# A change to a kernel

A Trainium2 kernel in Tile. Each change is traced through the code before it is run; then its result is given, and at the end why.

## The inputs

From the reference program:

~~~python
D_MODEL = 1024
BATCH = 1
SEQ = 256
DEPTH = 2
CHUNK = 64
EPS = 1e-6
CONV_CH = D_MODEL // 2
CONV_WIDTH = 31
GLA_HEADS = 4
GLA_DK = D_MODEL // 16
GLA_DV = D_MODEL // 8
GLA_GATE_RANK = 16
GLA_GATE_TAU = 16.0
FOX_HEADS = 16
FOX_HD = D_MODEL // FOX_HEADS
Q_BLOCK = 128
PEER_HEADS = 8
PEER_NKEYS = 128
PEER_N = PEER_NKEYS * PEER_NKEYS
PEER_QDIM = 256
PEER_TOPK = 16
PEER_TOKEN_BLOCK = 128
EVEN_IN = 2 * CONV_CH + 2 * GLA_HEADS * GLA_DK + 2 * GLA_HEADS * GLA_DV + GLA_GATE_RANK
ODD_IN = 3 * FOX_HEADS * FOX_HD + FOX_HEADS
DEPTH_2 = 1
N_Q_HEADS = 8
N_KV_HEADS = 2
HEAD_DIM = 64
Q_GROUP = N_Q_HEADS // N_KV_HEADS
ATT_WIDTH = N_Q_HEADS * HEAD_DIM
KV_WIDTH = N_KV_HEADS * HEAD_DIM
WINDOW = 128
ATT_BLOCK = 128
SGU_WIDTH = D_MODEL // 2
SGU_GROUPS = 8
SGU_GROUP_DIM = SGU_WIDTH // SGU_GROUPS
SGU_CHUNK = 128
N_BRANCHES = 2
IN_WIDTH = ATT_WIDTH + 2 * KV_WIDTH + 2 * SGU_WIDTH + N_BRANCHES * D_MODEL
D_FF = 256 * ((8 * D_MODEL // 3 + 255) // 256)
def setup_inputs(seed=0):
    out = dict(first_inputs(seed))
    for name, value in second_inputs(seed + 1).items():
        if name != "x":
            out[name + "_2"] = value
    return out
def setup_inputs(seed=0):
    import zlib
    import numpy as np
    out = dict(_drawn_inputs(seed))
    spreads = {}
    factors = {'ev_conv_ln_b': 4.533,
     'ev_gate_b': 2.918,
     'od_q_norm_g': 4.445,
     'od_k_norm_g': 4.658,
     'ffn_norm': 3.79,
     'q_norm_2': 8.0,
     'k_norm_2': 8.0,
     'sinks_2': 115.264,
     'sgu_norm_2': 5.371,
     'conv_b_2': 4.786,
     'b_s_2': 3.157,
     'ffn_norm_2': 2.836}
    for name, (base, spread) in spreads.items():
        noise = np.random.default_rng([zlib.crc32(name.encode()), seed]).standard_normal(out[name].shape)
        drawn = base * np.exp(spread * noise) if base else spread * noise
        out[name] = jnp.asarray(drawn.astype(out[name].dtype))
    for name, factor in factors.items():
        out[name] = (out[name] * factor).astype(out[name].dtype)
    return out
~~~

## The kernel

This version passes the check below. Parts that the changes do not touch are left out, as marked.

~~~python
from collections import deque
from contextlib import ExitStack
import numpy as np
import concourse.bass as bass
import concourse.tile as tile
from concourse import mybir
from concourse._compat import with_exitstack
F32 = mybir.dt.float32
F32R = mybir.dt.float32r
BF16 = mybir.dt.bfloat16
I32 = mybir.dt.int32
U32 = mybir.dt.uint32
AF = mybir.ActivationFunctionType
OP = mybir.AluOpType
AX = mybir.AxisListType
PSUM = bass.MemoryType.PSUM
P = 128
S = 256
D = 1024
KD = 8
EPS = 1e-6
NEG = -1e30
NFF = 22
NUP = 44
CONVW = 31
NCAND = 50
NCH = 128
# ... lines 28 to 33 stand in the diff
def _blk_t(w):
    c = w.shape[1] // P
    return w.reshape(KD, P, c, P).transpose(2, 1, 0, 3).reshape(c, P, KD * P)
def _layout_cols():
    names = [("ev_norm", 8), ("od_norm", 8), ("ffn0", 8), ("ffn1", 8), ("mix2", 8), ("ffn2", 8),
             ("convw", 4 * CONVW), ("convb", 4), ("lng", 4), ("lnb", 4), ("glag", 1),
             ("odq", 1), ("odk", 1), ("q2", 1), ("k2", 1), ("sinks", 8),
             ("cw2", 3 * NUP), ("cb2", NUP), ("fgb", 16)]
    off, at = {}, 0
    for n, w in names:
        off[n] = (at, w)
        at += w
# ... lines 46 to 53 left out
def _constants():
    i = np.arange(P)
    ident = np.eye(P, dtype=np.float32)
    ones = np.ones((P, P), np.float32)
    bd64 = (i[:, None] // 64 == i[None, :] // 64).astype(np.float32)
    upper = (i[:, None] <= i[None, :]).astype(np.float32)
    tri64 = upper * bd64 / 16.0
# ... lines 61 to 63 left out
    for half in LEVELS:
        blk = i // (2 * half)
        second = (i // half) % 2
        lm.append(((blk[:, None] == blk[None, :]) & (second[:, None] == 0) & (second[None, :] == 1)))
    lm.append(i[:, None] == i[None, :])
    lmask = np.stack(lm, 1).astype(np.float32).reshape(P, 7 * P)
# ... lines 70 to 78 left out
    return {
        "c_base": np.concatenate([ident, ones, bd64, upper, tri64, iota, causal], 1).astype(np.float32),
        "c_lmask": lmask,
# ... lines 82 to 84 left out
def _pairs():
    out = []
    for a in range(16):
        for b in range(16):
            if (a + 1) * (b + 1) <= 16:
                out.append((a, b))
    return out
assert len(_pairs()) == NCAND
def host_layout(v):
    v = {k: np.asarray(x) for k, x in v.items()}
    o = dict(_constants())
    o["xT"] = v["x"][0].reshape(S, KD, P).transpose(2, 1, 0)
# ... lines 97 to 99 left out
    parts = {
        "ev_norm": _cols(v["ev_norm_mix"][0]), "od_norm": _cols(v["od_norm_mix"][0]),
        "ffn0": _cols(v["ffn_norm"][0]), "ffn1": _cols(v["ffn_norm"][1]),
        "mix2": _cols(v["mix_norm_2"][0]), "ffn2": _cols(v["ffn_norm_2"][0]),
        "convw": v["ev_conv_w"][0].reshape(CONVW, 4, P).transpose(2, 1, 0).reshape(P, 4 * CONVW),
        "convb": _cols(v["ev_conv_b"][0]), "lng": _cols(v["ev_conv_ln_g"][0]),
        "lnb": _cols(v["ev_conv_ln_b"][0]), "glag": _cols(v["ev_gla_norm_g"][0]),
# ... lines 107 to 113 left out
    o["gw2"] = np.concatenate([v["ev_gate_w2"][0], v["ev_gate_b"]], 0)
# ... lines 115 to 118 left out
    o["glrw"] = w[:, 2560:2576].reshape(KD, P, 16).transpose(1, 0, 2).reshape(P, KD * 16)
# ... lines 120 to 126 left out
    o["fzw"] = w[:, 3072:3088].reshape(KD, P, 16).transpose(1, 0, 2).reshape(P, KD * 16)
    o["s_odd"] = np.concatenate([
        w[:, 2048:3072].reshape(KD, P, D), _blk_t(w[:, 0:1024]), _blk_t(w[:, 1024:2048]),
        _blk_t(v["od_w_out"][0])])
    for l in range(2):
        o[f"s_wq{l}"] = _blk_t(v["peer_wq"][l])
        o[f"keys{l}"] = v["peer_keys"][l].reshape(16, P, P).transpose(2, 0, 1).reshape(P, 16 * P)
        o[f"s_u{l}"] = v["peer_u"][l].reshape(P, P, KD, P).transpose(1, 3, 2, 0).reshape(NCH, P, D)
# ... lines 135 to 137 left out
    half = lambda m: m.reshape(4, P, 4, 2, P).transpose(2, 1, 3, 0, 4).reshape(4, P, D)
    ga, gb = _blk_t(w[:, 1792:2816]), _blk_t(w[:, 2816:3840])
    o["s_mix2"] = np.concatenate([
        _blk_t(w[:, 512:640]), _blk_t(w[:, 640:768]), nat(w[:, 1280:1792]), _blk_t(w[:, 0:512][:, hp]),
        _blk_t(w[:, 768:1280]), ga, gb,
        half(v["w_oa_2"][0][hp]), half(v["w_ob_2"][0]), _blk_t(v["w_out_2"][0])])
    up = _blk_t(v["w_up_2"][0])
    o["s_up"] = np.stack([up[:NFF], up[NFF:]], 1).reshape(NUP, P, D)
    o["s_down"] = (v["w_down_2"][0].reshape(NFF, P, KD, P).transpose(2, 0, 1, 3)
# ... lines 147 to 150 left out
class Background:
    def __init__(self):
        self.q = deque()
        self.credit = 0.0
    def add(self, gen):
        self.q.append(gen)
    def _one(self):
        try:
            return next(self.q[0])
        except StopIteration:
            self.q.popleft()
            return 0.0
    def run(self, ns):
        if not self.q:
            self.credit = 0.0
            return
        self.credit += ns
        while self.q and self.credit > 0:
            self.credit -= self._one()
    def drain(self):
# ... lines 171 to 176 stand in the diff
        self.raw_n, self.parts_n, self.look = raw, parts, look
        self.raws, self.split = deque(), deque()
        self.i_dma = self.i_split = self.i_use = 0
        self.n = len(aps)
    def _dma(self):
        t = self.pool.tile([P, D], F32, tag="w_raw", name="w_raw", bufs=self.raw_n)
        self.nc.sync.dma_start(t, self.aps[self.i_dma])
        self.raws.append(t)
        self.i_dma += 1
    def _split(self):
        nc = self.nc
        while self.i_dma < min(self.n, self.i_split + self.raw_n):
            self._dma()
        raw = self.raws.popleft()
        hi = self.pool.tile([P, D], F32R, tag="w_hi", name="w_hi", bufs=self.parts_n)
        lo = self.pool.tile([P, D], F32R, tag="w_lo", name="w_lo", bufs=self.parts_n)
        nc.scalar.activation(hi, raw, AF.Copy)
        nc.vector.tensor_sub(lo, raw, hi.bitcast(F32))
        self.split.append((hi, lo))
        self.i_split += 1
    def prime(self):
        while self.i_split < min(self.n, self.i_use + self.look):
            self._split()
    def get(self):
        self.i_use += 1
        while self.i_split < min(self.n, self.i_use + self.look):
# ... lines 203 to 205 left out
def body(ctx: ExitStack, tc: tile.TileContext, a, out, phases=(0, 6)):
    nc = tc.nc
    ctx.enter_context(tc.manual_schedule())
    base = ctx.enter_context(tc.tile_pool(name="base", bufs=1))
    ring = ctx.enter_context(tc.tile_pool(name="ring", bufs=1))
    psum = ctx.enter_context(tc.tile_pool(name="psum", bufs=1, space=PSUM))
    def pj(name="pj"):
        return psum.tile([P, 512], F32, tag="pj", name=name, bufs=2)
    def pa(name="pa"):
        return psum.tile([P, 512], F32, tag="pa", name=name, bufs=2)
    def acc(i, name="acc"):
        return psum.tile([P, 512], F32, tag=f"acc{i}", name=f"{name}{i}")
    xT = base.tile([P, KD, S], F32, name="xT")
    cols = base.tile([P, NCOLS], F32, name="cols")
    cb = base.tile([P, 7 * P], F32, name="cb")
    epst = base.tile([P, 1], F32, name="epst")
    nc.sync.dma_start(xT, a["xT"])
    nc.gpsimd.dma_start(cb, a["c_base"])
    nc.gpsimd.dma_start(cols, a["colp"])
    scr = base.tile([P, 1], F32, name="scr")
    nc.vector.memset(epst, EPS)
    ident, ones, bd64, upper, tri64, iota, causal = [cb[:, i * P:(i + 1) * P] for i in range(7)]
    def col(name, i=0, n=1):
        at, w = COLS[name]
        assert i + n <= w
        return cols[:, at + i:at + i + n]
    aps = []
    for name, n in STREAM:
        for i in range(n):
# ... lines 235 to 241 stand in the diff
        mm(o, l[0], r[0], start, False)
        mm(o, l[0], r[1], False, False)
        mm(o, l[1], r[0], False, stop)
    def split_to(hi, lo, src):
        nc.scalar.activation(hi, src, AF.Copy)
        nc.vector.tensor_sub(lo, src, hi.bitcast(F32))
    def new_h(pool):
        return (pool.tile([P, KD, S], F32R, name="h_hi", tag="h_hi"),
                pool.tile([P, KD, S], F32R, name="h_lo", tag="h_lo"))
    def preload(func):
        nc.scalar.activation(scr, epst, func)
    def bcast_rows(o, src):
        nc.tensor.transpose(o, src.to_broadcast([P, P]), ident)
    def norm_h(pool, gain, room=None):
        h = new_h(pool)
        if room is None:
            room = pool.tile([P, 4, S], F32, name="n_room")
        ps = pa("n_ps")
        for k in range(KD):
            sq = room[:, k % 2]
            nc.scalar.activation(sq, xT[:, k], AF.Square)
            for tb in range(2):
                mm(ps[:, tb:tb + 1], sq[:, tb * P:(tb + 1) * P], ones[:, 0:1], k == 0 and tb == 0, k == KD - 1)
        rs = base.tile([P, 2], F32, name="n_rs", tag="n_rs")
        nc.scalar.activation(rs, ps[:, 0:2], AF.Sqrt, bias=epst, scale=1.0 / D)
        nc.vector.reciprocal(rs, rs)
        rb = pa("n_rb")
        for tb in range(2):
            bcast_rows(rb[:, tb * P:(tb + 1) * P], rs[:, tb:tb + 1])
        for k in range(KD):
            t = room[:, 2 + k % 2]
# ... lines 273 to 284 stand in the diff
            mm3(o, wk, [t[:, k] for t in h], k == 0, k == KD - 1)
    def residual(n, ps):
        nc.vector.tensor_add(xT[:, n], xT[:, n], ps)
    def even():
# ... lines 289 to 359 stand in the diff
                    k = 2 * j + kk
# ... lines 361 to 485 stand in the diff
            tp = es.enter_context(tc.tile_pool(name=f"pe_t{l}", bufs=2))
            X = sp.tile([P, NCH, S], F32, name="X")
            NT = 12
            tail = X.rearrange("p c t -> p (c t)")
            cur = [NCH * S]
            def carve(n):
                cur[0] -= n
                return tail[:, cur[0]:cur[0] + n]
            qT = carve(16 * S).rearrange("p (b t) -> p b t", b=16)
            keys = carve(16 * P)
            sc = carve(32 * P).rearrange("p (b t n) -> p b t n", b=16, t=2)
            sc2 = [carve(P) for _ in range(2)]
# ... lines 498 to 514 left out
            h = norm_h(sp, f"ffn{l}", room=X[:, 0:4])
            routed = sp.tile([P, 4, S], F32, name="routed")
            e1T, ne1T, e2T, gT = [routed[:, i] for i in range(4)]
            def topk(b, tb):
                e, hd = b % 2, b // 2
                s, s2 = sc[:, b, tb], sc2[tb]
                vv, ii = v16[:, tb, e, hd], iu[:, tb, e, hd]
# ... lines 522 to 524 left out
                yield 600
                nc.vector.max_index(ii[:, 0:8], vv[:, 0:8], s)
                nc.vector.max_index(ii[:, 8:16], vv[:, 8:16], s2)
                yield 400
            def route():
                nc.vector.tensor_copy(i16.rearrange("p t e h r -> p (t e h r)"),
                                      iu.rearrange("p t e h r -> p (t e h r)"))
                nc.vector.tensor_scalar(i16[:, :, 0].rearrange("p t h r -> p t (h r)"),
                                        i16[:, :, 0].rearrange("p t h r -> p t (h r)"), 128.0, None, op0=OP.mult)
                yield 600
                for src, dst in ((v16, cand), (i16, pay)):
                    for tb in range(2):
                        d = dst[:, tb * 8:(tb + 1) * 8]
                        at = 0
                        for r in range(5):
                            nb = 16 // (r + 1)
                            nc.vector.tensor_add(d[:, :, at:at + nb], src[:, tb, 1, :, 0:nb],
                                                 src[:, tb, 0, :, r:r + 1].to_broadcast([P, 8, nb]))
                            at += nb
                        for r in range(5, 8):
                            nc.vector.tensor_add(d[:, :, at:at + 2], src[:, tb, 1, :, 0:2],
                                                 src[:, tb, 0, :, r:r + 1].to_broadcast([P, 8, 2]))
                            at += 2
                        nc.vector.tensor_add(d[:, :, at:at + 8], src[:, tb, 0, :, 8:16],
                                             src[:, tb, 1, :, 0:1].to_broadcast([P, 8, 8]))
                        assert at + 8 == NCAND
                        yield 1200
                for g in range(16):
# ... lines 553 to 558 left out
                    yield 650
                nc.vector.tensor_copy(pf, pu)
                for g in range(16):
                    eq = eqt[g % 2]
                    nc.vector.tensor_tensor(eq, iota[:, 0:NCAND].unsqueeze(1).to_broadcast([P, 16, NCAND]),
                                            pf[:, g].unsqueeze(2).to_broadcast([P, 16, NCAND]), op=OP.is_equal)
                    nc.vector.tensor_tensor(eq, eq, pay[:, g].unsqueeze(1).to_broadcast([P, 16, NCAND]), op=OP.mult)
                    nc.vector.tensor_reduce(ef[:, g], eq, axis=AX.X, op=OP.add)
                    yield 2700
                nc.vector.tensor_copy(gsum, gv[:, :, 0])
                nc.vector.tensor_sub(gv, gv, gsum.unsqueeze(2).to_broadcast([P, 16, 16]))
                nc.scalar.activation(gv, gv, AF.Exp)
                nc.vector.tensor_reduce(gsum, gv, axis=AX.X, op=OP.add)
                nc.vector.reciprocal(gsum, gsum)
                nc.vector.tensor_mul(gv, gv, gsum.unsqueeze(2).to_broadcast([P, 16, 16]))
                yield 1200
                ef2 = ef.rearrange("p g r -> p (g r)")
                nc.vector.tensor_copy(ei, ef2)
                nc.vector.tensor_single_scalar(ei, ei, 7, op=OP.arith_shift_right)
                nc.vector.tensor_copy(e1, ei)
                nc.vector.scalar_tensor_tensor(e2, e1, -128.0, ef2, op0=OP.mult, op1=OP.add)
                yield 900
                gv2 = gv.rearrange("p g r -> p (g r)")
                for src, dst in ((e1, e1T), (e2, e2T), (gv2, gT)):
                    ps = pa("rt")
                    for tb in range(2):
                        nc.tensor.transpose(ps[:, tb * P:(tb + 1) * P], src[:, tb * P:(tb + 1) * P], ident)
# ... lines 586 to 662 left out
            bg.drain()
# ... lines 664 to 684 left out
    def odd():
        with ExitStack() as es:
            sp = es.enter_context(tc.tile_pool(name="od", bufs=1))
            tp = es.enter_context(tc.tile_pool(name="od_t", bufs=2))
# ... lines 689 to 703 left out
            zab = sp.tile([P, 2, 16], F32, name="fzab")
# ... lines 705 to 708 left out
            f2 = lambda t: t.rearrange("p a b -> p (a b)")
            nc.vector.scalar_tensor_tensor(f2(lf), f2(z), 0.0, f2(zab), op0=OP.min, op1=OP.subtract)
            va = [acc(i, "va") for i in range(4)]
            vn = sp.tile([P, 2, D], F32, name="vn")
# ... lines 713 to 733 left out
            sq = sp.tile([P, 16, S], F32, name="qk_sq")
# ... lines 735 to 739 left out
            for b in range(0, 16, 2):
                ps = pa("qn_ps")
                mm(ps, bd64, sq[:, b:b + 2].rearrange("p a b -> p (a b)"), True, True)
                nc.scalar.activation(sq[:, b:b + 2].rearrange("p a b -> p (a b)"), ps, AF.Sqrt,
                                     bias=epst, scale=1.0 / 64)
# ... lines 745 to 750 left out
            for b in range(8):
                po = acc(2 + b % 2, "po")
                for e in range(2):
                    hd = 2 * b + e
                    pr = slice(e * 64, (e + 1) * 64)
# ... lines 756 to 790 left out
    def mix2():
        with ExitStack() as es:
            sp = es.enter_context(tc.tile_pool(name="m2", bufs=1))
            tp = es.enter_context(tc.tile_pool(name="m2_t", bufs=2))
# ... lines 795 to 805 left out
            f2 = lambda t: t.rearrange("p a b -> p (a b)")
            qk = sp.tile([P, 5, S], F32, name="qk")
            sq = sp.tile([P, 5, S], F32, name="qk_sq")
# ... lines 809 to 813 left out
            vn = sp.tile([P, 2, P], F32, name="vn")
# ... lines 815 to 822 left out
            for j in range(4):
                w = st.get()
                for kk in range(2):
                    k = 2 * j + kk
                    for tb in range(2):
                        hk = [t[:, k, tb * P:(tb + 1) * P] for t in h]
                        mm3(va[tb], hk, [t[:, kk * 512:(kk + 1) * 512] for t in w], k == 0, k == KD - 1)
            for b in range(4):
                ps = pj("q_ps")
                proj_t(h, ps[:, :S])
                nc.vector.tensor_copy(qk[:, b], ps[:, :S])
                nc.scalar.activation(sq[:, b], qk[:, b], AF.Square)
# ... lines 835 to 837 left out
            for b in range(4):
                ps = pj("su_ps")
                proj_t(h, ps[:, :S])
                nc.scalar.activation(su[:, b], ps[:, :S], AF.Gelu_apprx_tanh)
            ssq = sp.tile([P, 2], F32, name="ssq")
            for tb in range(2):
                t = tp.tile([P, 512], F32, name="svsq", tag="t512")
                nc.scalar.activation(t, sv[:, tb], AF.Square, accum_out=ssq[:, tb:tb + 1])
            nc.scalar.activation(ssq, ssq, AF.Sqrt, bias=epst, scale=1.0 / 512)
            for b0, n in ((0, 2), (2, 2), (4, 1)):
                ps = pa("qn_ps")
                mm(ps[:, :n * S], bd64, f2(sq[:, b0:b0 + n]), True, True)
                nc.scalar.activation(f2(sq[:, b0:b0 + n]), ps[:, :n * S], AF.Sqrt, bias=epst, scale=1.0 / 64)
            nc.vector.reciprocal(sq, sq)
            for b in range(5):
                nc.vector.scalar_tensor_tensor(qk[:, b], qk[:, b], col("q2" if b < 4 else "k2"), sq[:, b],
                                               op0=OP.mult, op1=OP.mult)
            nc.vector.tensor_scalar(qk[:, 0:4], qk[:, 0:4], 0.125, None, op0=OP.mult)
            nc.vector.reciprocal(ssq, ssq)
            for tb in range(2):
                nc.vector.scalar_tensor_tensor(sv[:, tb], sv[:, tb], ssq[:, tb:tb + 1], sgug,
                                               op0=OP.mult, op1=OP.mult)
# ... lines 860 to 862 left out
            for p in range(4):
                ps = pa("mx_ps")
                for e in range(2):
                    g = 2 * p + e
                    o = ps[e * 64:(e + 1) * 64]
                    for tb in range(2):
                        mm(o[:, tb * P:(tb + 1) * P], sv[:, tb, g * 64:(g + 1) * 64], wsT[:, g], tb == 0, False)
                        mm(o[:, tb * P:(tb + 1) * P], ones[0:1, 0:64], bs[:, g], False, True)
                nc.vector.tensor_mul(ys[:, p], ps[:, :S], su[:, p])
                split_to(yg[0][:, p], yg[1][:, p], ys[:, p])
            def attend(b):
                po = acc(2 + b % 2, "po")
                for e in range(2):
                    hd = b + 4 * e
                    pr = slice(e * 64, (e + 1) * 64)
                    lg = acc(e, "lg")
                    lt = [lg[:, 0:P], lg[:, P:P + S]]
                    for tb in range(2):
                        n = (tb + 1) * P
                        mm(lt[tb], qk[pr, b, tb * P:(tb + 1) * P], qk[pr, 4, 0:n], tb == 0, False)
                        mm(lt[tb], ident, alibi[:, hd, S - n:S], False, True)
                    mx = tp.tile([P, 6], F32, name="mx", tag="mx", bufs=4)
                    pb = tp.tile([P, 3, P], F32, name="pb", tag="pb", bufs=3)
                    for tb in range(2):
                        pbt = pb[:, 0] if tb == 0 else pb[:, 1:3].rearrange("p a b -> p (a b)")
                        nc.vector.tensor_reduce(mx[:, tb:tb + 1], lt[tb], axis=AX.X, op=OP.max)
                        nc.vector.tensor_scalar(mx[:, tb:tb + 1], mx[:, tb:tb + 1], col("sinks", hd), -1.0,
                                                op0=OP.max, op1=OP.mult)
                        nc.scalar.activation(pbt, lt[tb], AF.Exp, bias=mx[:, tb:tb + 1],
                                             accum_out=mx[:, 2 + tb:3 + tb])
                        nc.scalar.activation(mx[:, 4 + tb:5 + tb], mx[:, tb:tb + 1], AF.Exp, bias=col("sinks", hd))
                    nc.vector.tensor_add(mx[:, 2:4], mx[:, 2:4], mx[:, 4:6])
                    nc.vector.reciprocal(mx[:, 2:4], mx[:, 2:4])
                    for tb in range(2):
                        pbt = pb[:, 0] if tb == 0 else pb[:, 1:3].rearrange("p a b -> p (a b)")
                        nc.vector.tensor_scalar(pbt, pbt, mx[:, 2 + tb:3 + tb], None, op0=OP.mult)
                    pt = pa("pt")
                    for j in range(3):
                        nc.tensor.transpose(pt[:, j * P:(j + 1) * P], pb[:, j], ident)
                    pts = tp.tile([P, 3, P], F32, name="pts", tag="pts", bufs=3)
                    nc.vector.tensor_copy(pts.rearrange("p a b -> p (a b)"), pt[:, :3 * P])
                    hv = slice(e * 64, (e + 1) * 64)
                    mm(po[pr, 0:P], vn[:, 0, hv], pts[:, 0], True, True)
                    mm(po[pr, P:S], vn[:, 0, hv], pts[:, 1], False, False)
                    mm(po[pr, P:S], vn[:, 1, hv], pts[:, 2], False, True)
                split_to(ya[0][:, b], ya[1][:, b], po[:, :S])
            gt = sp.tile([P, 16, S], F32, name="gt")
            for b in range(16):
                ps = pj("g_ps")
                proj_t(h, ps[:, :S])
                nc.vector.tensor_copy(gt[:, b], ps[:, :S])
                if b % 4 == 3:
                    attend(b // 4)
            for i in range(4):
                nc.scalar.activation(f2(gt[:, 4 * i:4 * i + 4]), f2(gt[:, 4 * i:4 * i + 4]), AF.Sigmoid)
            for nm, y in (("a", ya), ("b", yg)):
                for j in range(4):
                    w = st.get()
# ... lines 921 to 927 stand in the diff
                            nc.vector.tensor_mul(gt[:, 8 + n], gt[:, 8 + n], ps[:, :S])
                            nc.vector.tensor_add(gt[:, n], gt[:, n], gt[:, 8 + n])
                            split_to(h[0][:, n], h[1][:, n], gt[:, n])
            for n in range(KD):
                ps = pj("wo")
                proj_t(h, ps[:, :S])
                residual(n, ps[:, :S])
    def mlp():
        with ExitStack() as es:
            sp = es.enter_context(tc.tile_pool(name="ml", bufs=1))
            tp = es.enter_context(tc.tile_pool(name="ml_t", bufs=2))
            h = norm_h(sp, "ffn2")
            m = (sp.tile([P, NFF, S], F32R, name="m_hi"), sp.tile([P, NFF, S], F32R, name="m_lo"))
            def conv(ps, b):
                z = tp.tile([P, S], F32, name="z", tag="z", bufs=4)
                w = lambda j: col("cw2", 3 * b + j)
                nc.scalar.activation(z, ps[:, :S], AF.Identity, scale=w(2), bias=col("cb2", b))
                for j in (1, 0):
                    s = 2 - j
                    nc.vector.scalar_tensor_tensor(z[:, s:], ps[:, :S - s], w(j), z[:, s:], op0=OP.mult, op1=OP.add)
                return z
            for i in range(NFF):
                zz = []
                for e in range(2):
                    ps = pj("up")
                    proj_t(h, ps[:, :S])
                    zz.append(conv(ps, i + e * NFF))
                sg = tp.tile([P, S], F32, name="sg", tag="sg")
                nc.scalar.activation(sg, zz[0], AF.Silu)
                nc.vector.tensor_mul(sg, sg, zz[1])
                split_to(m[0][:, i], m[1][:, i], sg)
            w = None
            for n in range(KD):
                ps = pj("dn")
                for i in range(NFF):
# ... lines 963 to 965 left out
                    mm3(ps[:, :S], [t[:, (f % 8) * P:(f % 8 + 1) * P] for t in w], [t[:, i] for t in m],
                        i == 0, i == NFF - 1)
                residual(n, ps[:, :S])
# ... lines 969 to 975 left out
def kernel(**inputs):
# ... lines 977 to 981 left out
    out = nc.dram_tensor("out_xT", (P, KD, S), F32, kind="ExternalOutput").ap()
# ... lines 983 to 987 left out
~~~

## The check

Each version is built for the chip and then run in the instruction-level simulator with its race detector on. The run must end, and the outputs must be finite and agree with the reference within bounds. A version can fail by a data race, a semaphore race, a deadlock, NaN or inf, wrong values, a read of memory that it has not written, or a refusal by the build. The simulator fills memory that was never written with NaN and refuses most reads of bytes that still belong to an earlier tile. Tile gives a tile its slot at its first write; tiles of one tag take their slots in the order in which the code first writes them, while other ready work may be reordered; a deadlock over slots is found when the kernel is built.

## Change 1, to the kernel above

~~~diff
--- before.py
+++ after.py
@@ -28,6 +28,8 @@
 LEVELS = (32, 16, 8, 4, 2, 1)
 ACT_HOT = 3
 G_COST = 1500
+E_SLACK = 1500
+CONV_PE = 8
 U_SLACK = 1500
 def _cols(v):
     return np.asarray(v).reshape(-1, P).T
@@ -171,6 +173,16 @@
         while self.q:
             self._one()
         self.credit = 0.0
+class Flow:
+    def __init__(self):
+        self.active = []
+    def add(self, gen):
+        self.active.append(gen)
+    def step(self):
+        self.active = [g for g in self.active if next(g, self) is not self]
+    def drain(self):
+        while self.active:
+            self.step()
 class Stream:
     def __init__(self, nc, pool, aps, raw, parts, look):
         self.nc, self.pool, self.aps = nc, pool, aps
@@ -235,7 +247,7 @@
             aps.append(a[name][i])
     st = Stream(nc, ring, aps, raw=3, parts=3, look=2)
     bg = Background()
-    hw = {}
+    flow = Flow()
     def mm(o, l, r, start, stop):
         nc.tensor.matmul(o, l, r, start=start, stop=stop, skip_group_check=True)
     def mm3(o, l, r, start, stop):
@@ -273,12 +285,19 @@
             nc.vector.scalar_tensor_tensor(t, xT[:, k], col(gain, k), rb[:, :S], op0=OP.mult, op1=OP.mult)
             split_to(h[0][:, k], h[1][:, k], t)
         return h
-    def proj_t(h, o, nk=KD, start=True, stop=True, w=None, w_off=0):
+    def proj_t(h, o, ks=tuple(range(KD)), w=None, w_off=0):
         if w is None:
             w = st.get()
-        for k in range(nk):
+        for k in ks:
             wk = [t[:, w_off + k * P:w_off + (k + 1) * P] for t in w]
-            mm3(o, wk, [t[:, k] for t in h], start and k == 0, stop and k == nk - 1)
+            mm3(o, wk, [t[:, k] for t in h], k == ks[0], k == ks[-1])
+    def out_proj(y, ks=tuple(range(KD))):
+        for n in range(KD):
+            ps = pj("wo")
+            proj_t(y, ps[:, :S], ks)
+            residual(n, ps[:, :S])
+            if n == KD - 3:
+                preload(AF.Sqrt)
     def proj_small(h, w, o, m):
         for k in range(KD):
             wk = [t[:, k * m:(k + 1) * m] for t in w]
@@ -289,71 +308,132 @@
         with ExitStack() as es:
             sp = es.enter_context(tc.tile_pool(name="ev", bufs=1))
             tp = es.enter_context(tc.tile_pool(name="ev_t", bufs=2))
-            h = norm_h(sp, "ev_norm")
             gw = sp.tile([P, KD * 16], F32, name="glrw")
             gw2 = sp.tile([17, S], F32, name="gw2")
             lmask = sp.tile([P, 7, P], F32, name="lmask")
             nc.gpsimd.dma_start(gw, a["glrw"])
             nc.gpsimd.dma_start(gw2, a["gw2"])
             nc.gpsimd.dma_start(lmask, a["c_lmask"].rearrange("p (l t) -> p l t", l=7))
-            gws = (sp.tile([P, KD * 16], F32R, name="gws_h"), sp.tile([P, KD * 16], F32R, name="gws_l"))
-            split_to(gws[0], gws[1], gw)
+            h = norm_h(sp, "ev_norm")
+            f2 = lambda t: t.rearrange("p a b -> p (a b)")
             y = (sp.tile([P, KD, S], F32R, name="y_hi"), sp.tile([P, KD, S], F32R, name="y_lo"))
-            glr = sp.tile([17, S], F32, name="glr")
-            nc.vector.memset(glr, 1.0)
-            ps = pa("glr_ps")
-            proj_small(h, gws, ps[:16, :S], 16)
-            nc.scalar.activation(glr[:16], ps[:16, :S], AF.Copy)
-            la = sp.tile([P, 2, S], F32, name="la")
-            ps = pa("z_ps")
-            for tb in range(2):
-                mm(ps[:, tb * S:(tb + 1) * S], glr[:, tb * P:(tb + 1) * P], gw2, tb == 0, tb == 1)
-            zab = tp.tile([P, 512], F32, name="zab", tag="t512")
-            nc.scalar.activation(zab, ps, AF.Abs)
-            nc.scalar.activation(zab, zab, AF.Exp, scale=-1.0)
-            nc.scalar.activation(zab, zab, AF.Ln, bias=1.0)
-            nc.vector.scalar_tensor_tensor(la.rearrange("p a b -> p (a b)"), ps, 0.0, zab,
-                                           op0=OP.min, op1=OP.subtract)
-            bT = sp.tile([P, 2, S], F32, name="bT")
-            ps = pa("b_ps")
-            for p in range(2):
-                for tb in range(2):
-                    mm(ps[:, p * S + tb * P:p * S + (tb + 1) * P], la[:, tb, p * P:(p + 1) * P], tri64,
-                       p + tb == 0, p + tb == 2)
-            nc.vector.tensor_copy(bT.rearrange("p a b -> p (a b)"), ps)
             ub = sp.tile([P, 4, 30 + S], F32, name="ub")
             yc = sp.tile([P, 4, S], F32, name="yc")
             nc.vector.memset(ub[:, :, 0:30], 0.0)
-            def conv(c):
-                nc.vector.tensor_scalar(yc[:, c], ub[:, c, 0:S], col("convw", c * CONVW), col("convb", c),
-                                        op0=OP.mult, op1=OP.add)
-                yield 250
-                for j in range(1, CONVW):
+            kT = sp.tile([P, 2, S], F32, name="kT")
+            qT = sp.tile([P, 2, S], F32, name="qT")
+            bT = sp.tile([P, 2, S], F32, name="bT")
+            vn = sp.tile([P, 2, 512], F32, name="vn")
+            sr = sp.tile([P, 4, S], F32, name="sr")
+            eb = sp.tile([P, 2, S], F32, name="eb")
+            qe = sp.tile([P, 2, S], F32, name="qe")
+            kd = sp.tile([P, 2, S], F32, name="kd")
+            kdn = sp.tile([P, 2, S], F32, name="kdn")
+            stt = sp.tile([P, 2, 3, P], F32, name="state")
+            zs = [sp.tile([P, 2, S], F32, name=f"z{half}") for half in LEVELS]
+            def decays():
+                gws = (sp.tile([P, KD * 16], F32R, name="gws_h"), sp.tile([P, KD * 16], F32R, name="gws_l"))
+                split_to(gws[0], gws[1], gw)
+                yield
+                glr = sp.tile([17, S], F32, name="glr")
+                nc.vector.memset(glr, 1.0)
+                ps = pa("glr_ps")
+                proj_small(h, gws, ps[:16, :S], 16)
+                yield
+                nc.scalar.activation(glr[:16], ps[:16, :S], AF.Copy)
+                yield
+                la = sp.tile([P, 2, S], F32, name="la")
+                ps = pa("z_ps")
+                for tb in range(2):
+                    mm(ps[:, tb * S:(tb + 1) * S], glr[:, tb * P:(tb + 1) * P], gw2, tb == 0, tb == 1)
+                yield
+                zab = tp.tile([P, 512], F32, name="zab", tag="t512")
+                nc.scalar.activation(zab, ps, AF.Abs)
+                nc.scalar.activation(zab, zab, AF.Exp, scale=-1.0)
+                nc.scalar.activation(zab, zab, AF.Ln, bias=1.0)
+                nc.vector.scalar_tensor_tensor(f2(la), ps, 0.0, zab, op0=OP.min, op1=OP.subtract)
+                yield
+                ps = pa("b_ps")
+                for p in range(2):
+                    for tb in range(2):
+                        mm(ps[:, p * S + tb * P:p * S + (tb + 1) * P], la[:, tb, p * P:(p + 1) * P], tri64,
+                           p + tb == 0, p + tb == 2)
+                yield
+                nc.vector.tensor_copy(f2(bT), ps)
+                yield
+            def conv(c, pe):
+                nc.vector.tensor_scalar(yc[:, c], pe, col("convb", c), None, op0=OP.add)
+                yield 400
+                for j in range(CONV_PE, CONVW):
                     nc.vector.scalar_tensor_tensor(yc[:, c], ub[:, c, j:j + S], col("convw", c * CONVW + j),
                                                    yc[:, c], op0=OP.mult, op1=OP.add)
-                    yield 340
+                    yield 400
+            def conv_pe(c, pe):
+                for j in range(CONV_PE):
+                    dg = tp.tile([P, P], F32, name="dg", tag="dg", bufs=4)
+                    nc.scalar.activation(dg, ident, AF.Copy, scale=col("convw", c * CONVW + j))
+                    mm(pe, dg, ub[:, c, j:j + S], j == 0 and c % 2 == 0, j == CONV_PE - 1)
+                    if j % 2:
+                        yield
+                bg.add(conv(c, pe))
+            flow.add(decays())
+            pe = [acc(2, "pe"), acc(3, "pe")]
             for c in range(4):
                 pv = pj("aval")
                 proj_t(h, pv[:, :S])
+                flow.step()
+                bg.run(E_SLACK)
                 pg = pj("agate")
                 proj_t(h, pg[:, :S])
                 sg = tp.tile([P, S], F32, name="sg", tag="t256")
                 nc.scalar.activation(sg, pg[:, :S], AF.Sigmoid)
                 nc.vector.tensor_mul(ub[:, c, 30:], pv[:, :S], sg)
-                bg.add(conv(c))
-                bg.run(2400)
-            kq = []
-            for n in range(2):
-                t = sp.tile([P, 2, S], F32, name=f"kq{n}")
+                flow.add(conv_pe(c, pe[c // 2][:, (c % 2) * S:(c % 2 + 1) * S]))
+                flow.step()
+                bg.run(E_SLACK)
+            for t, scale in ((kT, 1.0), (qT, 0.125)):
                 for p in range(2):
                     ps = pj("kq")
                     proj_t(h, ps[:, :S])
-                    nc.scalar.activation(t[:, p], ps[:, :S], AF.Copy, scale=(1.0, 0.125)[n])
-                    bg.run(1200)
-                kq.append(t)
-            kT, qT = kq
+                    nc.scalar.activation(t[:, p], ps[:, :S], AF.Copy, scale=scale)
+                    flow.step()
+                    bg.run(E_SLACK)
+            flow.drain()
+            def levels():
+                nc.scalar.activation(f2(eb), f2(bT), AF.Exp)
+                b4 = f2(bT).rearrange("p (c t) -> p c t", t=64)
+                nc.vector.tensor_sub(f2(kd).rearrange("p (c t) -> p c t", t=64),
+                                     b4[:, :, 63:64].to_broadcast([P, 8, 64]), b4)
+                nc.scalar.activation(f2(kd), f2(kd), AF.Exp)
+                nc.vector.tensor_mul(f2(qe), f2(qT), f2(eb))
+                nc.vector.tensor_mul(f2(kd), f2(kd), f2(kT))
+                yield
+                ps = pa("kd_ps")
+                for tb in range(2):
+                    for p in range(2):
+                        nc.tensor.transpose(ps[:, tb * S + p * P:tb * S + (p + 1) * P],
+                                            kd[:, p, tb * P:(tb + 1) * P], ident)
+                nc.scalar.activation(f2(kdn), ps, AF.Copy)
+                v4 = lambda t, half: f2(t).rearrange("p (b s t) -> p b s t", s=2, t=half)
+                for half, z in zip(LEVELS, zs):
+                    nb = 512 // (2 * half)
+                    bb = f2(bT).rearrange("p (b t) -> p b t", t=2 * half)
+                    nc.vector.tensor_sub(f2(z).rearrange("p (b t) -> p b t", t=2 * half), bb,
+                                         bb[:, :, half - 1:half].to_broadcast([P, nb, 2 * half]))
+                    zz = v4(z, half)
+                    nc.scalar.activation(zz[:, :, 0], zz[:, :, 0], AF.Exp, scale=-1.0)
+                    nc.scalar.activation(zz[:, :, 1], zz[:, :, 1], AF.Exp)
+                    if half in (16, 4):
+                        yield
+                yield
+                for half, z in zip(LEVELS, zs):
+                    zz = v4(z, half)
+                    nc.vector.tensor_mul(zz[:, :, 0], zz[:, :, 0], v4(kT, half)[:, :, 0])
+                    nc.vector.tensor_mul(zz[:, :, 1], zz[:, :, 1], v4(qT, half)[:, :, 1])
+                    if half in (16, 4):
+                        yield
+            flow.add(levels())
             va = [acc(0, "va"), acc(1, "va")]
-            vn = sp.tile([P, 2, 512], F32, name="vn")
             for j in range(4):
                 w = st.get()
                 for kk in range(2):
@@ -361,125 +441,114 @@
                     for tb in range(2):
                         hk = [t[:, k, tb * P:(tb + 1) * P] for t in h]
                         mm3(va[tb], hk, [t[:, kk * 512:(kk + 1) * 512] for t in w], k == 0, k == KD - 1)
-                bg.run(1200)
+                flow.step()
+                bg.run(E_SLACK)
             for tb in range(2):
                 nc.scalar.activation(vn[:, tb], va[tb], AF.Copy)
-            f2 = lambda t: t.rearrange("p a b -> p (a b)")
-            eb = sp.tile([P, 2, S], F32, name="eb")
-            qe = sp.tile([P, 2, S], F32, name="qe")
-            kd = sp.tile([P, 2, S], F32, name="kd")
-            nc.scalar.activation(f2(eb), f2(bT), AF.Exp)
-            nc.vector.tensor_mul(f2(qe), f2(qT), f2(eb))
-            b4 = f2(bT).rearrange("p (c t) -> p c t", t=64)
-            nc.vector.tensor_sub(f2(kd).rearrange("p (c t) -> p c t", t=64),
-                                 b4[:, :, 63:64].to_broadcast([P, 8, 64]), b4)
-            nc.scalar.activation(f2(kd), f2(kd), AF.Exp)
-            nc.vector.tensor_mul(f2(kd), f2(kd), f2(kT))
-            zs = []
-            for half in LEVELS:
-                z = sp.tile([P, 2, S], F32, name=f"z{half}")
-                v4 = lambda t: f2(t).rearrange("p (b s t) -> p b s t", s=2, t=half)
-                nb = 512 // (2 * half)
-                bb = f2(bT).rearrange("p (b t) -> p b t", t=2 * half)
-                nc.vector.tensor_sub(f2(z).rearrange("p (b t) -> p b t", t=2 * half), bb,
-                                     bb[:, :, half - 1:half].to_broadcast([P, nb, 2 * half]))
-                nc.scalar.activation(v4(z)[:, :, 0], v4(z)[:, :, 0], AF.Exp, scale=-1.0)
-                nc.scalar.activation(v4(z)[:, :, 1], v4(z)[:, :, 1], AF.Exp)
-                nc.vector.tensor_mul(v4(z)[:, :, 0], v4(z)[:, :, 0], v4(kT)[:, :, 0])
-                nc.vector.tensor_mul(v4(z)[:, :, 1], v4(z)[:, :, 1], v4(qT)[:, :, 1])
-                zs.append((z, z))
-            zs.append((kT, qT))
-            kdn = sp.tile([P, 2, S], F32, name="kdn")
-            ps = pa("kd_ps")
-            for tb in range(2):
-                for p in range(2):
-                    nc.tensor.transpose(ps[:, tb * S + p * P:tb * S + (p + 1) * P],
-                                        kd[:, p, tb * P:(tb + 1) * P], ident)
-            nc.vector.tensor_copy(f2(kdn), ps)
-            sr = sp.tile([P, 4, S], F32, name="sr")
-            def rproj(c):
+            flow.drain()
+            def states():
+                for c in range(3):
+                    tb, r = divmod(c, 2)
+                    ps = pa("s_ps")
+                    for p in range(2):
+                        for e in range(2):
+                            hd = 2 * p + e
+                            mm(ps[e * 64:(e + 1) * 64, p * P:(p + 1) * P],
+                               kdn[r * 64:(r + 1) * 64, tb, hd * 64:(hd + 1) * 64],
+                               vn[r * 64:(r + 1) * 64, tb, hd * P:(hd + 1) * P], p == 0, True)
+                    for p in range(2):
+                        if c == 0:
+                            nc.vector.tensor_copy(stt[:, p, 0], ps[:, p * P:(p + 1) * P])
+                        else:
+                            nc.vector.scalar_tensor_tensor(stt[:, p, c], stt[:, p, c - 1],
+                                                           eb[:, p, c * 64 + 63:c * 64 + 64],
+                                                           ps[:, p * P:(p + 1) * P], op0=OP.mult, op1=OP.add)
+                    yield
+            zl = [(z, z) for z in zs] + [(kT, qT)]
+            oT = [acc(0, "oT"), acc(1, "oT")]
+            started = set()
+            def inner(hd, tb):
+                p, e = divmod(hd, 2)
+                pr = slice(e * 64, (e + 1) * 64)
+                ts = slice(tb * P, (tb + 1) * P)
+                pm = [pj("pm"), pa("pm")] if tb else [acc(2, "pm"), acc(3, "pm")]
+                for l, (za, zb) in enumerate(zl):
+                    mm(pm[l // 4][:, (l % 4) * P:(l % 4 + 1) * P], za[pr, p, ts], zb[pr, p, ts],
+                       l % 4 == 0, True)
+                yield
+                sm = tp.tile([P, 7, P], F32, name="sm", tag="sm", bufs=3)
+                nc.vector.tensor_mul(f2(sm[:, :4]), pm[0], f2(lmask[:, :4]))
+                nc.vector.tensor_mul(f2(sm[:, 4:]), pm[1][:, :3 * P], f2(lmask[:, 4:]))
+                yield
+                for l in range(7):
+                    mm(oT[p][:, e * S + tb * P:e * S + (tb + 1) * P], vn[:, tb, hd * P:(hd + 1) * P], sm[:, l],
+                       p not in started, l == 6)
+                    started.add(p)
+                for c in (2 * tb, 2 * tb + 1):
+                    if c > 0:
+                        mm(oT[p][:, e * S + c * 64:e * S + (c + 1) * 64], stt[pr, p, c - 1],
+                           qe[pr, p, c * 64:(c + 1) * 64], False, True)
+                yield
+            flow.add(states())
+            for hd in range(4):
                 ps = pj("r")
                 proj_t(h, ps[:, :S])
-                nc.scalar.activation(sr[:, c], ps[:, :S], AF.Silu)
-            states = {}
-            stt = sp.tile([P, 2, 3, P], F32, name="state")
-            for c in range(3):
-                tb, r = divmod(c, 2)
-                ps = pa("s_ps")
-                for p in range(2):
-                    for e in range(2):
-                        hd = 2 * p + e
-                        mm(ps[e * 64:(e + 1) * 64, p * P:(p + 1) * P],
-                           kdn[r * 64:(r + 1) * 64, tb, hd * 64:(hd + 1) * 64],
-                           vn[r * 64:(r + 1) * 64, tb, hd * P:(hd + 1) * P], p == 0, True)
-                for p in range(2):
-                    if c == 0:
-                        nc.vector.tensor_copy(stt[:, p, 0], ps[:, p * P:(p + 1) * P])
-                    else:
-                        nc.vector.scalar_tensor_tensor(stt[:, p, c], stt[:, p, c - 1],
-                                                       eb[:, p, c * 64 + 63:c * 64 + 64],
-                                                       ps[:, p * P:(p + 1) * P], op0=OP.mult, op1=OP.add)
-            oT = [acc(0, "oT"), acc(1, "oT")]
-            for p in range(2):
-                for e in range(2):
-                    hd = 2 * p + e
-                    pr = slice(e * 64, (e + 1) * 64)
-                    rproj(hd)
-                    for tb in range(2):
-                        ts = slice(tb * P, (tb + 1) * P)
-                        o = oT[p][:, e * S + tb * P:e * S + (tb + 1) * P]
-                        pm = [acc(2, "pm"), acc(3, "pm")]
-                        for l, (zl, zr) in enumerate(zs):
-                            mm(pm[l // 4][:, (l % 4) * P:(l % 4 + 1) * P], zl[pr, p, ts], zr[pr, p, ts],
-                               l % 4 == 0, True)
-                        sm = tp.tile([P, 7, P], F32, name="sm", tag="sm")
-                        nc.vector.tensor_mul(sm[:, :4].rearrange("p l t -> p (l t)"), pm[0],
-                                             lmask[:, :4].rearrange("p l t -> p (l t)"))
-                        nc.vector.tensor_mul(sm[:, 4:].rearrange("p l t -> p (l t)"), pm[1][:, :3 * P],
-                                             lmask[:, 4:].rearrange("p l t -> p (l t)"))
-                        bg.run(600)
-                        for l in range(7):
-                            mm(o, vn[:, tb, hd * P:(hd + 1) * P], sm[:, l], e == 0 and tb == 0 and l == 0, l == 6)
-                        for c in (2 * tb, 2 * tb + 1):
-                            if c > 0:
-                                mm(oT[p][:, e * S + c * 64:e * S + (c + 1) * 64], stt[pr, p, c - 1],
-                                   qe[pr, p, c * 64:(c + 1) * 64], False, True)
-            bg.drain()
+                nc.scalar.activation(sr[:, hd], ps[:, :S], AF.Silu)
+                flow.step()
+                bg.run(E_SLACK / 2)
+                for tb in range(2):
+                    flow.add(inner(hd, tb))
+                    flow.step()
+                    bg.run(E_SLACK / 2)
+            preload(AF.Sqrt)
+            flow.drain()
+            ps = pa("o_ps")
             for p in range(2):
                 sq = tp.tile([P, 512], F32, name="osq", tag="t512")
                 nc.scalar.activation(sq, oT[p], AF.Square)
-                ps = pa("o_ps")
-                mm(ps, ones, sq, True, True)
-                rs = tp.tile([P, 512], F32, name="ors", tag="t512")
-                nc.scalar.activation(rs, ps, AF.Sqrt, bias=epst, scale=1.0 / P)
-                nc.vector.reciprocal(rs, rs)
+                for i in range(4):
+                    mm(ps[:, 4 * p + i:4 * p + i + 1], sq[:, i * P:(i + 1) * P], ones[:, 0:1], p + i == 0, True)
+            rs = tp.tile([P, 8], F32, name="ors", tag="ors")
+            nc.scalar.activation(rs, ps[:, 0:8], AF.Sqrt, bias=epst, scale=1.0 / P)
+            nc.vector.reciprocal(rs, rs)
+            bg.run(3000)
+            for p in range(2):
+                rb = acc(2 + p, "rb")
+                for i in range(4):
+                    bcast_rows(rb[:, i * P:(i + 1) * P], rs[:, 4 * p + i:4 * p + i + 1])
+                g = f2(sr[:, 2 * p:2 * p + 2])
+                nc.vector.tensor_mul(g, g, rb)
                 t = tp.tile([P, 512], F32, name="oy", tag="t512")
-                nc.vector.scalar_tensor_tensor(t, oT[p], col("glag"), rs, op0=OP.mult, op1=OP.mult)
-                nc.vector.tensor_mul(t, t, sr[:, 2 * p:2 * p + 2].rearrange("p a b -> p (a b)"))
-                split_to(y[0][:, 4 + 2 * p:6 + 2 * p].rearrange("p a b -> p (a b)"),
-                         y[1][:, 4 + 2 * p:6 + 2 * p].rearrange("p a b -> p (a b)"), t)
+                nc.vector.scalar_tensor_tensor(t, oT[p], col("glag"), g, op0=OP.mult, op1=OP.mult)
+                split_to(f2(y[0][:, 4 + 2 * p:6 + 2 * p]), f2(y[1][:, 4 + 2 * p:6 + 2 * p]), t)
+            bg.drain()
+            st2 = tp.tile([P, 4], F32, name="cst", tag="cst")
             ps = pa("mu_ps")
             for c in range(4):
-                mm(ps[:, :S], ones, yc[:, c], c == 0, c == 3)
-            mu = tp.tile([P, S], F32, name="mu", tag="t256")
-            nc.scalar.activation(mu, ps[:, :S], AF.Copy, scale=1.0 / 512)
+                for tb in range(2):
+                    mm(ps[:, tb:tb + 1], yc[:, c, tb * P:(tb + 1) * P], ones[:, 0:1], c + tb == 0, c == 3)
+            nc.vector.tensor_scalar(st2[:, 0:2], ps[:, 0:2], 1.0 / 512, None, op0=OP.mult)
+            mb = pa("mu_b")
+            for tb in range(2):
+                bcast_rows(mb[:, tb * P:(tb + 1) * P], st2[:, tb:tb + 1])
             sq = sp.tile([P, 4, S], F32, name="csq")
             ps = pa("var_ps")
             for c in range(4):
-                nc.vector.tensor_sub(yc[:, c], yc[:, c], mu)
+                nc.vector.tensor_sub(yc[:, c], yc[:, c], mb[:, :S])
                 nc.scalar.activation(sq[:, c], yc[:, c], AF.Square)
-                mm(ps[:, :S], ones, sq[:, c], c == 0, c == 3)
-            rs = tp.tile([P, S], F32, name="crs", tag="t256")
-            nc.scalar.activation(rs, ps[:, :S], AF.Sqrt, bias=epst, scale=1.0 / 512)
-            nc.vector.reciprocal(rs, rs)
+                for tb in range(2):
+                    mm(ps[:, tb:tb + 1], sq[:, c, tb * P:(tb + 1) * P], ones[:, 0:1], c + tb == 0, c == 3)
+            nc.scalar.activation(st2[:, 2:4], ps[:, 0:2], AF.Sqrt, bias=epst, scale=1.0 / 512)
+            preload(AF.Silu)
+            nc.vector.reciprocal(st2[:, 2:4], st2[:, 2:4])
+            rb = pa("rs_b")
+            for tb in range(2):
+                bcast_rows(rb[:, tb * P:(tb + 1) * P], st2[:, 2 + tb:3 + tb])
             for c in range(4):
-                nc.vector.tensor_mul(yc[:, c], yc[:, c], rs)
+                nc.vector.tensor_mul(yc[:, c], yc[:, c], rb[:, :S])
                 nc.scalar.activation(sq[:, c], yc[:, c], AF.Silu, scale=col("lng", c), bias=col("lnb", c))
                 split_to(y[0][:, c], y[1][:, c], sq[:, c])
-            for n in range(KD):
-                ps = pj("wo")
-                proj_t(y, ps[:, :S])
-                residual(n, ps[:, :S])
+            out_proj(y, (4, 5, 6, 7, 0, 1, 2, 3))
     def peer(l):
         with ExitStack() as es:
             sp = es.enter_context(tc.tile_pool(name=f"pe{l}", bufs=1))
@@ -921,7 +990,7 @@
                     for r in range(2):
                         n = 2 * j + r
                         ps = pj("o_ps")
-                        proj_t(y, ps[:, :S], nk=4, w=w, w_off=r * 512)
+                        proj_t(y, ps[:, :S], (0, 1, 2, 3), w=w, w_off=r * 512)
                         if nm == "a":
                             nc.vector.tensor_mul(gt[:, n], gt[:, n], ps[:, :S])
                         else:
~~~

### Trace

1. The hunks in order:
- Constants: `E_SLACK = 1500`, `CONV_PE = 8`.
- `Flow`: a list of generators; `step` advances each once, `drain` loops until the list is empty.
- `flow = Flow()` replaces `hw`.
- `proj_t` takes a tuple `ks`; `out_proj` is new and uses PSUM tag `pj` and `preload`.
- `even`, first part: SBUF tiles are declared early; `decays` uses tag `pa`; `conv_pe` makes `dg` tiles (bufs=4) and accumulates in `pe = [acc(2, "pe"), acc(3, "pe")]`; `conv` reads `pe` from the background queue; `levels` uses `pa`.
- `even`, second part: `states` (`pa`), `inner` (`acc2`/`acc3` for tb=0, `pj`/`pa` for tb=1, `oT` in `acc0`/`acc1`), `rb` in `acc2`/`acc3`, and norm statistics taken as columns.
- `mix2`: the call becomes `(0, 1, 2, 3)`.

2. `Flow.step`: `next(g, self) is not self`. A bare `yield` gives None, which keeps the generator. Exhaustion returns the default `self`, which drops it. A generator body may call `bg.add`, which touches another queue. This is sound.

3. `proj_t`: start holds at `ks[0]` and stop at `ks[-1]`. For `(4,5,6,7,0,1,2,3)` the first matmul is k=4, and each weight slice still matches its h block. In `mix2`, `w_off=r*512` with k=0..3 is the old indexing. These close.

4. Does interleaving `conv_pe(0)` and `conv_pe(1)` in one bank break accumulation? Start is `j == 0 and c % 2 == 0`, so only c=0 clears the bank, and `conv_pe(0)` j=0,1 is issued a step before `conv_pe(1)` begins. The columns of c=1 then have clear bits, so their j=0 matmul overwrites, as the Trainium skill's PSUM page states for `has_written`. The same holds for c=2 and c=3. The values are right: the taps j=0..7 go through diagonal weights on the PE and j=8..30 through the vector engine, with the bias added in `conv`.

5. PSUM space: tags `pj` 2, `pa` 2 and four `acc` make eight banks, as before. `acc2` and `acc3` have one slot each, so a new tile there must wait until every accessor of the old one is done. Who accesses `pe` last? `nc.vector.tensor_scalar(yc[:, c], pe, col("convb", c), ...)`, the first instruction of `conv(c, pe)`. It is not emitted by `conv_pe`; `bg.add(conv(c, pe))` only queues it. `Background._one` always advances `self.q[0]`, so `conv(2)` is untouched until `conv(0)` and `conv(1)` finish.

6. Cost per conv: one yield of 400 plus 23 yields (j=8..30), so 24 yields and 9600 of credit. `conv(1)` begins after 9600, `conv(2)` after 19200, `conv(3)` after 28800.

7. When does credit start? `conv_pe` needs four yielding steps and a fifth to finish.
- `conv_pe(0)`: c=0 second step (j=0,1), c=1 both steps (2–5), c=2 first step (6,7), c=2 second step finishes and queues `conv(0)`.
- Earlier `bg.run` calls see an empty queue and zero the credit.
- The runs that count are: c=2 second (1), c=3 both (2), the kT/qT loop (4), the va loop (4). That is 11 × 1500 = 16500.
- `conv(1)` is queued at the c=3 second step, `conv(2)` at the second kq step, `conv(3)` at the fourth. The queue never empties between, as `conv(0)` alone is worth 9600.

8. Head loop, hd=0: `proj_t`, Silu, `flow.step()` (`states` c=0), `bg.run(750)` brings the total to 17250, so about 44 yields. `conv(0)` is done and `conv(1)` is inside. Then `flow.add(inner(0, 0)); flow.step()` runs `pm = [acc(2, "pm"), acc(3, "pm")]` and its matmuls. `pm[0]` takes `acc2`: both readers of `pe[0]` (`conv(0)` and `conv(1)` first instructions) are already emitted, so that is fine. `pm[1]` takes `acc3` with the matmul for l=4. The readers of `pe[1]`, `conv(2)` and `conv(3)`, are not emitted yet.

9. Does anything emit `conv(2)` before the consumer of `pm[1]`? After that step, `bg.run(750)` makes 18000, 45 yields, still below 19200. For tb=1 the next `flow.step()` resumes `inner(0,0)`, which emits `nc.vector.tensor_mul(f2(sm[:, 4:]), pm[1][:, :3 * P], ...)`. So on the vector engine this multiply stands before `conv(2)`'s read of `pe[1]`.

10. The cycle: the `pm[1]` matmul waits for the slot of `acc3`; the slot is freed by `conv(2)` and `conv(3)` reading `pe[1]`; these follow, on the vector queue, the multiply that waits for the `pm[1]` matmul. `ctx.enter_context(tc.manual_schedule())` keeps that queue in the order written, so the later read cannot pass the blocked multiply.

11. `conv(3)` is worse: the loop gives 12 × 750 = 9000, total 25500, and `bg.run(3000)` gives 28500, short of 28800. So `conv(3)` first reads `pe[1]` in `bg.drain()`, after every `pm` of tb=0 and also after `acc(2 + p, "rb")` at p=1 has been requested in `acc3`.

12. Could the scheduler lift `conv(2)` and `conv(3)` ahead of the multiply? They depend on the `pe` matmuls, `ub`, `cols` and `yc`, so the data would allow it. But `ctx.enter_context(tc.manual_schedule())` asks for the order as written, and the whole background design relies on that order. The reordering rule leaves some doubt, no more.

13. Remaining places. `inner` with tb=1 uses `pj` and `pa`: the next `pj("r")` takes the slot of the earlier `r`, already read by Silu, and `pm` is read in the following step. `sm` bufs=3 covers the live products. `oT` starts once per p through `started`; `va` was read by the activation copies first. `dg` tiles are read by the matmul immediately following. Vector operands from PSUM number one per instruction: `(t, oT[p], col, g)` with g in SBUF, `(g, g, rb)`, `(yc, yc, mb)`. `stt` for c-1 is written by `states` in the hd=0 and hd=1 steps, ahead of the third stage of each `inner` in list order.

14. Weighing: arithmetic, bits and layouts hold. The one fault found is the single-slot `acc3` taken by `pm` while `pe[1]` still has readers placed behind `pm`'s own consumer. It is fixed by credit counts, not by timing, so it is expected as a slot deadlock found when the kernel is built.

Verdict before the run: it deadlocks (chance of passing: 9 in 100).

### Result

The version deadlocked.

~~~text
DeadlockException: Deadlock detected!
Tile pm3_925 (needed by I-930, InstMatmult from kernel.py::252) is waiting for a slot of tag 'acc3' of pool 'psum' (bufs=1); all of that tag's slots are held by pe3_183.
Tile w_raw_1035 (needed by I-1036, InstDMACopy from kernel.py::195) is waiting for a slot of tag 'w_raw' (without tag= or offset=, a tile's tag is its name) of pool 'ring' (bufs=3); all of that tag's slots are held by w_raw_832, w_raw_877, w_raw_956.
If the tiles on a line above must be live at the same time, raise bufs= for their tag or give some of them another tag.
  line 1052, in kernel: with tile.TileContext(nc) as tc:
~~~

## Trying a fix

Step 10 found this cycle. In the message, `pm3_925`, needed by matmul I-930, is `pm[1]` of `inner(0, 0)`, and `pe3_183` is `pe[1]`, the one slot of `acc3`. The repair must place the `pe` reads of `conv(2)` and `conv(3)` before `pm`, independent of credit, so they move into `conv_pe`, which `flow.drain()` finishes.

~~~diff
--- before.py
+++ after.py
@@ -362,7 +362,5 @@
                 nc.vector.tensor_copy(f2(bT), ps)
                 yield
-            def conv(c, pe):
-                nc.vector.tensor_scalar(yc[:, c], pe, col("convb", c), None, op0=OP.add)
-                yield 400
+            def conv(c):
                 for j in range(CONV_PE, CONVW):
                     nc.vector.scalar_tensor_tensor(yc[:, c], ub[:, c, j:j + S], col("convw", c * CONVW + j),
@@ -376,5 +374,6 @@
                     if j % 2:
                         yield
-                bg.add(conv(c, pe))
+                nc.vector.tensor_scalar(yc[:, c], pe, col("convb", c), None, op0=OP.add)
+                bg.add(conv(c))
             flow.add(decays())
             pe = [acc(2, "pe"), acc(3, "pe")]
~~~

All four reads of `pe` are now written by the `flow.drain()` after the `kT`/`qT` loop, so `acc2` and `acc3` are free for `pm` and later `rb`. No tile or space is added, and each `conv` still adds its 23 taps after the bias. The one-step life of `pm` in `pj` and `pa` recounts cleanly. The remaining risk is a value or build fault in the rewritten norm or diagonal taps that the deadlock hid. Chance of passing: 88 in 100.

The patched version passed the check.

The pass bears out that the late `pe` reads were the fault, and the check found no other fault behind the deadlock; the patched version was not run on a chip. The words "must place the `pe` reads of `conv(2)` and `conv(3)` before `pm`" are stricter than the fault requires: the reads have to stand ahead of the first instruction on the vector queue that waits, directly or through others, for `pm[1]`, and placing them before `pm` is one way to ensure it. In "so they move into `conv_pe`, which `flow.drain()` finishes", the last words are false: the fourth `kT`/`qT` step already finishes `conv_pe` for c=3. The patch cures the fault and gives up pacing these four reads by credit. The printed code shows no other such place.

## Why change 1 failed

A single-slot tag is not reusable until the old tile's last reader, and under `tc.manual_schedule()` that reader must not be written, on its engine, behind an instruction that waits, directly or through others, for the new tile; here one such instruction is the multiply that consumes `pm[1]`. The rule comes from the message and the code. The kernel before the change also put `pm` in `acc2` and `acc3`, but there the queued `conv` read no PSUM, so its credit could not hold a slot.

On a chip. The build stops while the instructions are being ordered, so no program exists and nothing reaches a chip.

The trace in hindsight. Steps 5 to 10 decided it. Recounted, 16500, 17250, 18000, 25500 and 28500 stand, against starts at 9600, 19200 and 28800. Step 13 is false in "written by `states` in the hd=0 and hd=1 steps": the three states are emitted in hd=0's three steps, and hd=1's first step only exhausts the generator. Step 4's "a step before" is off by one: `conv_pe(0)` issues j=0,1 in c=0's second step and `conv_pe(1)` begins in c=1's second step, two steps later, which leaves its conclusion unchanged. The result settles step 12's doubt: nothing lifted the later reads ahead of the multiply. The `rb` request in `acc3` named in step 11 would wait on the same late reader; the patched version lacks that wait, since the read is emitted before the heads.

To carry over. When a PSUM accumulator's last reader is moved into a credit-driven background queue, count the credit at which that reader is emitted, and check that no instruction ahead of it on its engine waits, directly or through others, for the next tile of the same single-slot tag.
